# A change to a kernel

A Trainium2 kernel in Tile for eight cores. Each change is traced through the code before it is run; then its result is given, and at the end why.

## The inputs

From the reference program:

~~~python
D_MODEL = 2048
BATCH = 1
SEQ = 256
DEPTH = 2
CHUNK = 64
Q_BLOCK = 128
N_MIXERS = 2
N_ATTN_LAYERS = (DEPTH + 1) // 2
N_GDN_LAYERS = DEPTH // 2
RMS_EPS = 1e-6
DIFF_HEADS = D_MODEL // 256
DIFF_HEAD_DIM = 128
DIFF_QK_DIM = 2 * DIFF_HEADS * DIFF_HEAD_DIM
DIFF_V_DIM = DIFF_HEADS * 2 * DIFF_HEAD_DIM
LAMBDA_STD = 0.1
GDN_HEAD_DIM = 128
GDN_QK_HEADS = D_MODEL // 128
GDN_V_HEADS = 2 * GDN_QK_HEADS
GDN_REPEAT = GDN_V_HEADS // GDN_QK_HEADS
GDN_KEY_DIM = GDN_QK_HEADS * GDN_HEAD_DIM
GDN_VALUE_DIM = GDN_V_HEADS * GDN_HEAD_DIM
GDN_CONV = 4
GDN_IN_DIM = 2 * GDN_KEY_DIM + 2 * GDN_VALUE_DIM + 2 * GDN_V_HEADS
D_FF = ((8 * D_MODEL // 3 + 127) // 128) * 128
FFN_CONV = 3
kernel_name = 'hybrid_diffattn_gdn_convffn'
~~~

The reference program's inputs, by name, type and shape, before any split over the cores:

~~~text
x: bfloat16 [1, 256, 2048]
mixer_norm: bfloat16 [2, 2048]
ffn_norm: bfloat16 [2, 2048]
diff_w_qkv: bfloat16 [1, 2048, 6144]
diff_q_norm: bfloat16 [1, 128]
diff_k_norm: bfloat16 [1, 128]
diff_lambda_q1: bfloat16 [1, 128]
diff_lambda_k1: bfloat16 [1, 128]
diff_lambda_q2: bfloat16 [1, 128]
diff_lambda_k2: bfloat16 [1, 128]
diff_subln: bfloat16 [1, 256]
diff_w_o: bfloat16 [1, 2048, 2048]
gdn_w_in: bfloat16 [1, 2048, 12352]
gdn_conv_w: bfloat16 [1, 4, 8192]
gdn_A_log: bfloat16 [1, 32]
gdn_dt_bias: bfloat16 [1, 32]
gdn_norm: bfloat16 [1, 128]
gdn_w_out: bfloat16 [1, 4096, 2048]
ffn_w_up: bfloat16 [2, 2048, 11008]
ffn_conv_w: bfloat16 [2, 3, 11008]
ffn_conv_b: bfloat16 [2, 11008]
ffn_w_down: bfloat16 [2, 5504, 2048]
~~~

## The kernel

This version passes the check below. Parts that the changes do not touch are left out, as marked.

~~~python
import numpy as np
import ml_dtypes
from concourse import mybir
import concourse.bass as bass
A = mybir.AluOpType
F = mybir.ActivationFunctionType
BF = mybir.dt.bfloat16
FH = mybir.dt.float16
FP = mybir.dt.float32
X_ = mybir.AxisListType.X
AXES = ("core_a", "core_b", "hbm")
def input_shard_spec():
    return {
        "diff_w_o": (None, None, AXES),
        "ffn_w_down": (None, None, AXES),
        "gdn_w_out": (None, None, AXES),
        "ffn_norm": (None, AXES),
    }
def _consts():
    j = np.arange(128)[:, None]
    i = np.arange(128)[None, :]
    us = (j < i).astype(np.float32)
    ui = (j <= i).astype(np.float32)
    m32 = -((j // 32 == i // 32) & (j < i)).astype(np.float32)
    o64 = ((j // 64 == i // 64) & (j // 32 < i // 32)).astype(np.float32)
    o128 = (j // 64 < i // 64).astype(np.float32)
    cb = np.concatenate([np.eye(128), us, ui, m32, m32.T, o64.T, o128.T], axis=1).astype(ml_dtypes.bfloat16)
    cf = np.concatenate([np.eye(128), ui, np.ones((128, 128))], axis=1).astype(np.float32)
    pos = np.arange(256)
    dist = np.abs(pos[:, None] - pos[None, :]).astype(np.float32)
    ok = (pos[None, :] // 64) <= (pos[:, None] // 64)
    tabs = []
    for h in range(8):
        t = np.where(ok, -(2.0 ** (-(h + 1))) * dist, -1e30)
        tabs.append(np.concatenate([t[:128, :128], t[128:, :]], axis=1))
    return cb, cf, np.stack(tabs).astype(ml_dtypes.bfloat16)
def kernel(tc, ins, outs):
    nc = tc.nc
    V, S, T, P = nc.vector, nc.scalar, nc.tensor, nc.gpsimd
    GRP = [list(range(8))]
# ... lines 41 to 50 left out
    def nosync(a, b):
        tc.add_manual_dep(a.ins, b.ins.name,
                          mybir.DependencyInfo(mybir.DependencyClass.NoSync, mybir.DependencyReason.DATA), reason="order")
    def table(name):
        p = S.preload_act_table_set(name)
        for u in tab["users"]:
            nosync(p, u)
        tab["pre"], tab["users"] = p, []
    def tact(*a, **k):
        i = S.activation(*a, **k)
        nosync(i, tab["pre"])
        tab["users"].append(i)
        return i
    def wdma(o, i):
        d = nc.sync.dma_start(out=o, in_=i)
        if gate[0] is not None:
            tc.add_manual_dep(d.ins, gate[0].ins.name,
                              mybir.DependencyInfo(mybir.DependencyClass.Sync, mybir.DependencyReason.DATA),
                              reason="gate")
    with tc.sbuf_pool(name="sb", bufs=1) as pool, tc.psum_pool(name="pp", bufs=1) as pp:
        def sb(name, shape, dt=BF):
            return pool.tile(shape, dt, name=name)
        def mmb(name, shape=(128, 512), dt=FP):
            return pp.tile(list(shape), dt, name=name, tag="mm", bufs=6)
        def smb(name, shape=(128, 512), dt=FP):
            return pp.tile(list(shape), dt, name=name, tag="sm", bufs=2)
# ... lines 77 to 79 left out
        WZ = sb("WZ", [128, 16, 512])
        UP = sb("UP", [128, 16, 1392])
        DN = sb("DN", [128, 6, 8, 256])
        BIG = sb("BIG", [128, 6, 8, 256])
        XT = sb("XT", [128, 2, 8, 256])
        wqkv = B1[:].rearrange("p (k c) -> p k c", k=16)
        xnat = B3[:, 0:4096].rearrange("p (t c) -> p t c", t=2)
        h0 = B3[:, 4096:8192].bitcast(FH).rearrange("p (k t) -> p k t", k=16)
        cb = sb("cb", [128, 7 * 128])
        cf = sb("cf", [128, 3 * 128], FP)
        bias = sb("bias", [128, 384])
        identb, us, ui, m32, m32t, o64t, o128t = [cb[:, i * 128:(i + 1) * 128] for i in range(7)]
        identf, utri, onesf = [cf[:, i * 128:(i + 1) * 128] for i in range(3)]
        identh = sb("identh", [128, 128], FH)
        onesb = sb("onesb", [128, 2])
        epst = sb("epst", [128, 1], FP)
# ... lines 96 to 99 left out
        V.memset(epst[:], 1e-6)
        nhalf = sb("nhalf", [128, 16], FP)
        V.memset(nhalf[:], -0.5)
        phalf = sb("phalf", [128, 16], FP)
        V.memset(phalf[:], 0.5)
        V0 = sb("V0", [16, 128])
        V1 = sb("V1", [15, 128])
        V2 = B2[0:16, 5120:5824]
        V3 = B2[0:4, 4096:5120]
        rows = lambda a: a.rearrange("(j p) -> j p", p=128)
        for c in range(2):
            for t in range(2):
# ... lines 112 to 124 left out
        for n, nm in enumerate(("q1", "k1", "q2", "k2")):
# ... lines 126 to 144 left out
        def load_up(l, parts=((0, 0), (0, 1), (0, 2), (0, 3), (0, 4), (1, 0), (1, 1), (1, 2), (1, 3), (1, 4))):
            d = ins["ffn_w_up"][l].rearrange("(r j p) c -> j p r c", p=128, j=2)
            u = UP[:].rearrange("p (r j) c -> j p r c", j=2)
            for j, rg in parts:
                if rg == 4:
                    wdma(u[j][:, :, 688:752], d[j][:, :, bass.ds(pid * 688 + 6128, 64)])
                    continue
                rs = slice(rg * 2, rg * 2 + 2)
                wdma(u[j][:, rs, 0:688], d[j][:, rs, bass.ds(pid * 688, 688)])
                wdma(u[j][:, rs, 752:1392], d[j][:, rs, bass.ds(pid * 688 + 5504, 640)])
        def load_dn(l, pieces=(0, 1, 2, 3, 4, 5)):
            d = ins["ffn_w_down"][l].rearrange("(r q) c -> r q c", q=688)
            for t in pieces:
                if t == 5:
                    wdma(DN[16:64, 5, :, :], d[:, 640:688, :].rearrange("r p c -> p r c"))
                    continue
                for rg in range(2):
                    rs = slice(rg * 4, rg * 4 + 4)
                    wdma(DN[:, t, rs, :], d[rs, t * 128:(t + 1) * 128, :].rearrange("r p c -> p r c"))
# ... lines 164 to 166 left out
        C1 = sb("C1", [128, 15], FP)
# ... lines 168 to 174 left out
        dno = [0]
        def dsb(shape, dt=BF):
            n = int(np.prod(shape)) * (2 if dt == FP else 1)
            v = dnf[:, dno[0]:dno[0] + n]
            dno[0] += n
            if dt != BF:
                v = v.bitcast(dt)
            return v
# ... lines 183 to 293 left out
        on = dsb([512]).rearrange("p (a b) -> p a b", a=2)
# ... lines 295 to 324 left out
        wqk = B3[:].rearrange("p (k c) -> p k c", k=16)
        wv = B1[:, 0:8192].rearrange("p (k c) -> p k c", k=16)
# ... lines 327 to 329 left out
        def load_small():
            with nc.allow_non_contiguous_dma("gates"):
                wdma(wba[:, :, 0:4], win[:, :, bass.ds(pid * 4 + 12288, 4)])
                wdma(wba[:, :, 4:8], win[:, :, bass.ds(pid * 4 + 12320, 4)])
                wdma(adt[:, 0, :], ins["gdn_A_log"][0:1, bass.ds(pid * 4, 4)].partition_broadcast(128))
                wdma(adt[:, 1, :], ins["gdn_dt_bias"][0:1, bass.ds(pid * 4, 4)].partition_broadcast(128))
        def load_qk():
            for kg in range(4):
                ks = slice(kg * 4, kg * 4 + 4)
                for n in range(2):
                    wdma(wqk[:, ks, n * 256:(n + 1) * 256], win[:, ks, bass.ds(pid * 256 + n * 2048, 256)])
        def load_v(kgs=(0, 1, 2, 3)):
            for kg in kgs:
                ks = slice(kg * 4, kg * 4 + 4)
                wdma(wv[:, ks, :], win[:, ks, bass.ds(pid * 512 + 4096, 512)])
        def load_z():
            for kg in range(4):
                ks = slice(kg * 4, kg * 4 + 4)
                wdma(WZ[:, ks, :], win[:, ks, bass.ds(pid * 512 + 8192, 512)])
        def load_wout():
            for kg in range(4):
                wdma(wout[:, kg * 8:kg * 8 + 8, :], wout_d[:, kg * 8:kg * 8 + 8, :])
        def hook_a(i):
            gate[0] = i
            load_up(0, ((1, 1), (1, 2)))
        def hook_up0(i):
            gate[0] = i
            load_up(0, ((1, 3), (1, 4)))
            load_dn(0)
            load_small()
        def hook_b(i):
            gate[0] = i
            load_qk()
            load_v((0, 1))
        xo = sb("xo", [128, 2, 256], FP)
        xg = sb("xg", [128, 2, 256])
        xog = sb("xog", [128, 2, 256], FP)
# ... lines 367 to 369 left out
        stsum = sb("stsum", [128, 2], FP)
        rT = sb("rT", [128, 2], FP)
        rB = sb("rB", [128, 256], FP)
        def mix_down(nm, ktiles, gcol, first, early_a=None, early_b=None, hook=None):
            pst = smb("pst" + nm)
            pms = [mmb("pd%s%d" % (nm, m), (128, 256)) for m in range(2)]
            seen = [0, 0]
            tot = [sum(1 for q in ktiles if q[0] == m) for m in range(2)]
            with tc.collective(replica_groups=GRP, shared_outs=[XT[:, 0], XT[:, 1], stall[:]], sems=3) as cc:
                if first:
                    for m in range(2):
                        for t in range(2):
                            T.matmul(pms[m][:, t * 128:(t + 1) * 128], xown[:, t, m * 128:(m + 1) * 128], identb,
                                     start=(t == 0), stop=False, skip_group_check=True)
                def flush(m):
                    pm = pms[m]
                    if first:
                        V.tensor_scalar(xg[:, m, :], pm[:], gcol[m], None, op0=A.mult)
                    else:
                        V.scalar_tensor_tensor(xg[:, m, :], pm[:], gcol[m], xog[:, m, :], op0=A.mult, op1=A.add)
                    cc.remote_dma_broadcast_einops(XT[:, m], xg[:, m, :], remote_sem=cc.sems[m], repeat="R p f -> S p R f")
                    if first:
                        S.activation(xo[:, m, :], pm[:], F.Copy)
                    else:
                        V.tensor_tensor(xo[:, m, :], pm[:], xo[:, m, :], op=A.add)
                    S.activation(sq[:, m, :], xo[:, m, :], F.Square)
                for (m, w, a, ts_) in ktiles:
                    i_ = T.matmul(pms[m][:, ts_], w[:, m * 128:(m + 1) * 128], a, start=(seen[m] == 0 and not first),
                             stop=(seen[m] == tot[m] - 1), skip_group_check=True)
                    if hook and m == 0 and seen[m] == 0:
                        hook(i_)
                    seen[m] += 1
                    if seen[m] == tot[m]:
                        flush(m)
                cc.wait_inc(cc.sems[0], 16, acquire=[XT[:, 0]])
                if early_a:
                    early_a()
                for m in range(2):
                    for t in range(2):
                        T.matmul(pst[:, t:t + 1], sq[:, m, t * 128:(t + 1) * 128], onesb[:, 0:1],
                                 start=(m == 0 and t == 0), stop=(m == 1 and t == 1), skip_group_check=True)
                V.tensor_copy(st[:], pst[:, 0:2])
                cc.remote_dma_broadcast_einops(stall[:], st[:], remote_sem=cc.sems[2], repeat="R p f -> S p R f")
                if early_b:
                    early_b()
                cc.wait_inc(cc.sems[1], 16, acquire=[XT[:, 1]])
                cc.wait_inc(cc.sems[2], 16, acquire=[stall[:]])
        def next_xog(gcol):
            for m in range(2):
                S.activation(xog[:, m, :], xo[:, m, :], F.Copy, scale=gcol[m])
        def rstd_tok(hook=None):
            i_ = V.tensor_reduce(stsum[:], stall[:].rearrange("p r t -> p t r"), X_, A.add)
            if hook:
                hook(i_)
            V.tensor_scalar(stsum[:], stsum[:], 1.0 / 2048, 1e-6, op0=A.mult, op1=A.add)
            P.tensor_tensor(rT[:], stsum[:], nhalf[:, 0:2], op=A.pow)
        def rstd_row(nm):
            pr = smb("pr" + nm)
            for t in range(2):
                T.matmul(pr[:, t * 128:(t + 1) * 128], rT[:, t:t + 1].broadcast_to([128, 128]), identf,
                         start=(t == 0), stop=(t == 1), skip_group_check=True)
            S.activation(rB[:], pr[:, 0:256], F.Copy)
        ub = sb("ub", [128, 2, 2, 258], FH)
        tb = sb("tb", [128, 2, 2, 256], FH)
        tc1 = sb("tc1", [128, 2, 2, 256], FH)
        tc0 = sb("tc0", [128, 2, 2, 256], FH)
        V.memset(ub[:, :, :, 0:2], 0.0)
        act = sb("act", [128, 6, 256])
        sil = sb("sil", [128, 2, 256])
        class Up:
            def __init__(self, l, nm):
                self.l, self.nm = l, nm
                self.banks = None
            def run(self, t, j):
# ... lines 444 to 448 left out
                for r in range(8):
                    k = r * 2 + j
                    for s in range(2 if t < 5 else 1):
                        lh = UP[:, k, s * 752 + t * 128: s * 752 + (t + 1) * 128] if t < 5 else UP[:, k, 624:752]
                        i_ = T.matmul(bank[:, s * 256:(s + 1) * 256], lh, XT[:, j, r, :],
                                      start=(j == 0 and r == 0 and s == 0), stop=(j == 1 and r == 7),
                                      skip_group_check=True)
            def early_a(self):
                self.run(0, 0)
            def early_b(self):
                for t in range(1, 6):
                    self.run(t, 0)
            def finish(self, hook=None):
                with tc.collective(replica_groups=GRP,
                                   shared_outs=[BIG[:, t] if t < 5 else BIG[0:64, t] for t in range(6)], sems=6) as cc:
# ... lines 464 to 507 left out
        def dn_tiles():
            r_ = []
            for t in range(6):
                for r in range(8):
                    sl = slice(0, 128) if t < 5 else slice(0, 64)
                    r_.append((DN[sl, t, r, :], BIG[sl, t, r, :]))
            return r_
        ALL = slice(0, 256)
        def dn_seq():
            ts_ = dn_tiles()
            return [(m, w, a, ALL) for m in range(2) for (w, a) in ts_]
# ... lines 519 to 522 left out
        up0 = Up(0, "f0")
        table("silu_and_others")
        mix_down("a", [(m, wo[:, r * 2 + j, :], BIG[:, j, r, :], ALL) for m in range(2) for j in range(2) for r in range(8)],
                 [C1[:, 8:9], C1[:, 9:10]], True, up0.early_a, up0.early_b, hook_a)
        up0.finish(hook_up0)
        next_xog(g1)
        korder = [r * 2 + j for j in range(2) for r in range(8)]
        xk = lambda k: XT[:, k % 2, k // 2, :]
        pair = {}
        def pairmm(nm, w, c0, js):
            if nm not in pair:
                pair[nm] = mmb("pp" + nm)
            pm = pair[nm]
            for j in js:
                for r in range(8):
                    for s_ in range(2):
                        i_ = T.matmul(pm[:, s_ * 256:(s_ + 1) * 256], w[:, r * 2 + j, c0 + s_ * 128:c0 + (s_ + 1) * 128],
                                      XT[:, j, r, :], start=(j == 0 and r == 0 and s_ == 0), stop=(j == 1 and r == 7),
                                      skip_group_check=True)
            return i_
        mix_down("b", dn_seq(), g1, False,
                 lambda: pairmm("k", wqk, 256, [0]), lambda: pairmm("q", wqk, 0, [0]), hook_b)
        man.__exit__(None, None, None)
        pg = smb("pg")
        for n, k in enumerate(korder):
            for t in range(2):
                T.matmul(pg[:, t * 8:(t + 1) * 8], xk(k)[:, t * 128:(t + 1) * 128], wba[:, k, :],
                         start=(n == 0 and t == 0), stop=(n == 15), skip_group_check=True)
        pairmm("k", wqk, 256, [1])
        def hook_g(i):
            gate[0] = i
            load_v((2, 3))
            load_z()
            load_wout()
            load_up(1)
            load_dn(1)
        rstd_tok(hook_g)
        rstd_row("g")
        pairmm("q", wqk, 0, [1])
        table("natural_log_exp_and_others")
        bgf = BIG[:].rearrange("p a r c -> p (a r c)")
        De = bgf[:, 0:3072].bitcast(FP).rearrange("p (a b) -> p a b", a=4)
        mats = [bgf[:, 3072 + i * 1024: 4096 + i * 1024].rearrange("p (m c) -> p m c", m=8) for i in range(8)]
        b3o = [0]
        def gsb(*shape):
            n = int(np.prod(shape))
            v = B3[:, b3o[0]:b3o[0] + n]
            b3o[0] += n
            if len(shape) == 2:
                return v.rearrange("p (a b) -> p a b", a=shape[0])
            return v.rearrange("p (a b c) -> p a b c", a=shape[0], b=shape[1])
        gu = sb("gu", [128, 2, 260], FH)
        V.memset(gu[:, :, 0:3], 0.0)
        qk = sb("qk", [128, 4, 256])
        Dm = sb("Dm", [128, 4, 384], FH)
        og = mats[5].rearrange("p (t h) c -> p t h c", t=2)
        ogT = mats[6].rearrange("p (t h) c -> p t (h c)", t=2)
        zz = gsb(2, 512)
        vv = gsb(4, 256)
        KK = gsb(2, 384)
        QK = gsb(2, 384)
        KD = gsb(4, 128)
        QD = gsb(4, 384)
        vs = gsb(2, 4, 128)
        uu = gsb(2, 4, 128)
        r1 = gsb(4, 128)
        N_, NT = mats[0], mats[1]
        def conv_pre(pm, n):
            V.tensor_tensor(gu[:, :, 3:259], pm[:].rearrange("p (s c) -> p s c", s=2),
                            rB[:].unsqueeze(1).broadcast_to([128, 2, 256]), op=A.mult)
            a3, a2, a1, a0 = tb[:, 0], tc1[:, 0], tb[:, 1], tc1[:, 1]
            for s_ in range(2):
                S.activation(a3[:, s_], gu[:, s_, 3:259], F.Copy, scale=C3[:, n + s_, 3:4])
                V.tensor_scalar(a1[:, s_], gu[:, s_, 1:257], C3[:, n + s_, 1:2], None, op0=A.mult)
                S.activation(a2[:, s_], gu[:, s_, 2:258], F.Copy, scale=C3[:, n + s_, 2:3])
                V.tensor_scalar(a0[:, s_], gu[:, s_, 0:256], C3[:, n + s_, 0:1], None, op0=A.mult)
            V.tensor_tensor(a1, a1, a0, op=A.add)
            V.tensor_tensor(a3, a3, a2, op=A.add)
            V.tensor_tensor(tc0[:, (n // 2) % 2], a3, a1, op=A.add)
            return tc0[:, (n // 2) % 2]
        gy = sb("gy", [128, 2, 8], FP)
        for t in range(2):
            V.tensor_scalar(gy[:, t, :], pg[:, t * 8:(t + 1) * 8], rT[:, t:t + 1], None, op0=A.mult)
        V.tensor_tensor(gy[:, :, 4:8], gy[:, :, 4:8], adt[:, 1:2, :].broadcast_to([128, 2, 4]), op=A.add)
        ge = sb("ge", [128, 2, 8], FP)
        V.tensor_scalar(ge[:, :, 0:4], gy[:, :, 0:4], -80.0, None, op0=A.max)
        V.scalar_tensor_tensor(ge[:, :, 4:8], gy[:, :, 4:8], -1.0, gy[:, :, 4:8], op0=A.mult, op1=A.max)
        ea = sb("ea", [128, 4], FP)
        tact(ea[:], adt[:, 0, :], F.Exp)
        tact(ge[:], ge[:], F.Exp, scale=-1.0)
        V.tensor_scalar(gy[:, :, 4:8], gy[:, :, 4:8], 0.0, None, op0=A.max)
        V.tensor_scalar(ea[:], ea[:], -1.0, None, op0=A.mult)
        V.tensor_scalar(ge[:], ge[:], 1.0, None, op0=A.add)
        gs = sb("gs", [128, 2, 4], FP)
        tact(gs[:], ge[:, :, 4:8], F.Ln)
        beta = sb("beta", [128, 2, 4], FP)
        V.reciprocal(beta[:], ge[:, :, 0:4])
        V.tensor_tensor(gs[:], gs[:], gy[:, :, 4:8], op=A.add)
        V.tensor_tensor(gs[:], gs[:], ea[:].unsqueeze(1).broadcast_to([128, 2, 4]), op=A.mult)
        pG = smb("pG")
        T.matmul(pG[:, 0:4], utri, gs[:, 0, :], start=True, stop=True, skip_group_check=True)
        T.matmul(pG[:, 4:8], utri, gs[:, 1, :], start=False, stop=False, skip_group_check=True)
        T.matmul(pG[:, 4:8], onesf, gs[:, 0, :], start=False, stop=True, skip_group_check=True)
        Gt = sb("Gt", [128, 2, 4], FP)
        V.tensor_copy(Gt[:], pG[:, 0:8].rearrange("p (a b) -> p a b", b=4))
        ck = conv_pre(pair["k"], 2)
        pairmm("v0", wv, 0, [0])
        for hp in range(2):
            pb = mmb("pGb%d" % hp)
            for hh in range(2):
                h = hp * 2 + hh
                gb0 = gs[:, 0, h:h + 1].broadcast_to([128, 128])
                gb1 = gs[:, 1, h:h + 1].broadcast_to([128, 128])
                o = hh * 256
                T.matmul(pb[:, o:o + 256], gb0, cf[:, 128:384], start=(hh == 0), stop=False, skip_group_check=True)
                T.matmul(pb[:, o + 128:o + 256], gb1, utri, start=False, stop=True, skip_group_check=True)
                V.tensor_scalar(De[:, h, 0:256], pb[:, o:o + 256], Gt[:, 0, h:h + 1], 0.0, op0=A.subtract, op1=A.min)
                V.tensor_scalar(De[:, h, 256:384], pb[:, o + 128:o + 256], Gt[:, 1, h:h + 1], 0.0, op0=A.subtract, op1=A.min)
        tact(Dm[:], De, F.Exp)
        table("silu_and_others")
        pls = smb("pls")
        gsq = sil
        def qk_fin(c, n):
            tact(qk[:, n:n + 2, :], c, F.Silu)
            V.tensor_tensor(gsq[:], qk[:, n:n + 2, :], qk[:, n:n + 2, :], op=A.mult)
        def qk_stat(n):
            for s_ in range(2):
                for t in range(2):
                    T.matmul(pls[:, t * 4 + n + s_:t * 4 + n + s_ + 1], gsq[:, s_, t * 128:(t + 1) * 128], onesb[:, 0:1],
                             start=(n == 2 and s_ == 0 and t == 0), stop=(n == 0 and s_ == 1 and t == 1), skip_group_check=True)
        qk_fin(ck, 2)
        pairmm("v0", wv, 0, [1])
        qk_stat(2)
        KKb = []
        for hq in range(2):
            pk = mmb("pkk%d" % hq)
            T.matmul(pk[:, 0:256], qk[:, 2 + hq, 0:128], qk[:, 2 + hq, :], start=True, stop=True)
            T.matmul(pk[:, 256:384], qk[:, 2 + hq, 128:256], qk[:, 2 + hq, 128:256], start=True, stop=True)
            KKb.append(pk)
        ls = sb("ls", [128, 2, 4], FP)
        lr = sb("lr", [128, 2, 4], FP)
        ri = sb("ri", [128, 2, 2], FP)
        cj = sb("cj", [128, 2, 4], FP)
        pls3 = pls[:, 0:8].rearrange("p (a b) -> p a b", b=4)
        nh4 = nhalf[:, 0:4].rearrange("p (a b) -> p a b", b=2)
        rk2 = sb("rk2", [128, 2, 2], FP)
        V.tensor_scalar(ls[:, :, 2:4], pls3[:, :, 2:4], 1e-6, None, op0=A.add)
        V.reciprocal(rk2[:], ls[:, :, 2:4])
        P.tensor_tensor(lr[:, :, 2:4], ls[:, :, 2:4], nh4, op=A.pow)
        for hq in range(2):
            V.tensor_tensor(cj[:, :, 2 * hq:2 * hq + 2], beta[:, :, 2 * hq:2 * hq + 2],
                            rk2[:, :, hq:hq + 1].broadcast_to([128, 2, 2]), op=A.mult)
        for hq in range(2):
            pk = KKb[hq]
            V.tensor_tensor(KK[:, hq, 0:128], pk[:, 0:128], us, op=A.mult)
            V.tensor_tensor(KK[:, hq, 256:384], pk[:, 256:384], us, op=A.mult)
            S.activation(KK[:, hq, 128:256], pk[:, 128:256], F.Copy)
            for h in (2 * hq, 2 * hq + 1):
                for b, c0 in ((0, 0), (1, 256)):
                    V.scalar_tensor_tensor(N_[:, b * 4 + h, :], KK[:, hq, c0:c0 + 128], cj[:, b, h:h + 1],
                                           Dm[:, h, c0:c0 + 128], op0=A.mult, op1=A.mult)
        zb = []
        fillers = []
        for w_ in range(2):
            for k2 in range(8):
                def f_(w_=w_, k2=k2):
                    if w_ == 0 and k2 == 0:
                        pair["v1"] = mmb("ppv1")
                    j, pm = w_, pair["v1"]
                    for s_ in range(2):
                        T.matmul(pm[:, s_ * 256:(s_ + 1) * 256], wv[:, k2 * 2 + j, 256 + s_ * 128:256 + (s_ + 1) * 128],
                                 XT[:, j, k2, :], start=(j == 0 and k2 == 0 and s_ == 0), stop=(j == 1 and k2 == 7),
                                 skip_group_check=True)
                fillers.append(f_)
        def v_fin(p):
            c = conv_pre(pair["v%d" % p], 4 + 2 * p)
            tact(vv[:, 2 * p:2 * p + 2, :], c, F.Silu)
        def v_tr(p):
            pt = smb("ptv%d" % p, (128, 512), BF)
            for s_ in range(2):
                for t in range(2):
                    T.transpose(pt[:, (t * 2 + s_) * 128:(t * 2 + s_ + 1) * 128], vv[:, 2 * p + s_, t * 128:(t + 1) * 128], identb)
            for t in range(2):
                V.tensor_scalar(vs[:, t, 2 * p:2 * p + 2, :], pt[:, t * 256:(t + 1) * 256].rearrange("p (a b) -> p a b", a=2),
                                ri[:, t, p:p + 1], None, op0=A.mult)
        zfill = []
        for t in range(2):
            for n, k in enumerate(korder):
                def f_(t=t, n=n, k=k):
                    if n == 0:
                        zb.append(mmb("pz%d" % t))
                    T.matmul(zb[t][:], xk(k)[:, t * 128:(t + 1) * 128], WZ[:, k, :], start=(n == 0), stop=(n == 15))
                    if n == 15:
                        tact(zz[:, t, :], zb[t][:], F.Silu, scale=rT[:, t:t + 1])
                zfill.append(f_)
        def fill(n, q_):
            for _ in range(min(n, len(q_))):
                q_.pop(0)()
# ... lines 721 to 729 left out
        V.tensor_tensor(Xa[0], N_, bc(m32), op=A.mult)
        S.activation(NT, pnt[:].rearrange("p (m c) -> p m c", m=8), F.Copy)
        V.tensor_tensor(XTa[0], NT, bc(m32t), op=A.mult)
        V.tensor_tensor(Sa, Xa[0], bc(identb), op=A.add)
        cnt = [0]
        def mm8(lhs, rhs, evac, nf=0, q_=None):
            for g in range(2):
                cnt[0] += 1
                pm = mmb("nw%d" % cnt[0])
                for m in range(4):
                    T.matmul(pm[:, m * 128:(m + 1) * 128], lhs[:, g * 4 + m, :], rhs[:, g * 4 + m, :], start=True, stop=True)
                evac(g, pm[:].rearrange("p (m c) -> p m c", m=4))
        def cp(dst):
            return lambda g, p: S.activation(dst[:, g * 4:g * 4 + 4, :], p, F.Copy)
        def cpv(dst):
            return lambda g, p: V.tensor_copy(dst[:, g * 4:g * 4 + 4, :], p)
        def acc(dst, src, op=A.add):
            return lambda g, p: V.tensor_tensor(dst[:, g * 4:g * 4 + 4, :], src[:, g * 4:g * 4 + 4, :], p, op=op)
        ck = conv_pre(pair["q"], 0)
        qk_fin(ck, 0)
        cur = 0
        for rnd in range(4):
            a, at, b, bt = Xa[cur], XTa[cur], Xa[1 - cur], XTa[1 - cur]
            mm8(a, at, cp(bt))
            if rnd < 3:
                mm8(at, a, cp(b))
            fill(4, fillers)
            mm8(bt, Sa, acc(Sa, Sa))
            if rnd == 0:
                v_fin(0)
                qk_stat(0)
                QKb = []
                for hq in range(2):
                    pk = mmb("pqk%d" % hq)
                    T.matmul(pk[:, 0:256], qk[:, 2 + hq, 0:128], qk[:, hq, :], start=True, stop=True)
                    T.matmul(pk[:, 256:384], qk[:, 2 + hq, 128:256], qk[:, hq, 128:256], start=True, stop=True)
                    V.tensor_tensor(QK[:, hq, 0:128], pk[:, 0:128], ui, op=A.mult)
                    S.activation(QK[:, hq, 128:256], pk[:, 128:256], F.Copy)
                    V.tensor_tensor(QK[:, hq, 256:384], pk[:, 256:384], ui, op=A.mult)
                V.tensor_tensor(ri[:], ls[:, :, 2:4], lr[:, :, 2:4], op=A.mult)
                V.tensor_scalar(ls[:, :, 0:2], pls3[:, :, 0:2], 1e-6, None, op0=A.add)
                P.tensor_tensor(lr[:, :, 0:2], ls[:, :, 0:2], nh4, op=A.pow)
            if rnd == 2:
                v_tr(0)
            cur = 1 - cur
        fill(99, fillers)
        pst_ = smb("pstT", (128, 1024), BF)
        for m in range(8):
            T.transpose(pst_[:, m * 128:(m + 1) * 128], Sa[:, m, :], identb)
        S.activation(STa, pst_[:].rearrange("p (m c) -> p m c", m=8), F.Copy)
        v_fin(1)
        NO, E = Xa[0], XTa[0]
        NO2, E2 = NT, XTa[1]
        V.tensor_tensor(NO, NT, bc(o64t), op=A.mult)
        V.tensor_tensor(NO2, NT, bc(o128t), op=A.mult)
# ... lines 785 to 791 left out
        for hq in range(2):
            P.tensor_tensor(KD[:, hq * 2:hq * 2 + 2, :], KK[:, hq:hq + 1, 128:256].broadcast_to([128, 2, 128]),
                            Dm[:, hq * 2:hq * 2 + 2, 128:256], op=A.mult)
        mm8(NO2, D2, cp(E2))
        for hq in range(2):
            V.tensor_tensor(QD[:, hq * 2:hq * 2 + 2, :], QK[:, hq:hq + 1, :].broadcast_to([128, 2, 384]),
                            Dm[:, hq * 2:hq * 2 + 2, :], op=A.mult)
        fill(4, zfill)
        mm8(D2T, E2, acc(D2, D2, A.subtract))
        TT = D2
        fill(4, zfill)
        hs = lambda p, h: p[:, h * 128:(h + 1) * 128]
        def scale_u(b, pw):
            for h in range(4):
                if h % 2 == 0:
                    V.tensor_scalar(uu[:, b, h, :], hs(pw, h), cj[:, b, h:h + 1], None, op0=A.mult)
                else:
                    S.activation(uu[:, b, h, :], hs(pw, h), F.Copy, scale=cj[:, b, h:h + 1])
        pw = mmb("pw0")
        for h in range(4):
            T.matmul(hs(pw, h), TT[:, h, :], vs[:, 0, h, :], start=True, stop=True)
        scale_u(0, pw)
        fill(4, zfill)
        pw1 = mmb("pw1")
        for h in range(4):
            T.matmul(hs(pw1, h), KD[:, h, :], uu[:, 0, h, :], start=True, stop=True)
        V.tensor_tensor(r1, vs[:, 1], pw1[:].rearrange("p (m c) -> p m c", m=4), op=A.subtract)
        po_ = [mmb("po0"), mmb("po1")]
        for h in range(4):
            T.matmul(hs(po_[0], h), QD[:, h, 0:128], uu[:, 0, h, :], start=True, stop=True)
        fill(4, zfill)
        pw2 = mmb("pw2")
        for h in range(4):
            T.matmul(hs(pw2, h), TT[:, 4 + h, :], r1[:, h, :], start=True, stop=True)
        scale_u(1, pw2)
        so = sb("so", [128, 2, 4], FP)
        q2 = sb("q2", [128, 2, 4], FP)
        of = sb("of", [128, 2, 4], FP)
        q3 = sb("q3", [128, 2, 4], FP)
        for hq in range(2):
            V.tensor_scalar(q2[:, :, hq * 2:hq * 2 + 2], lr[:, :, hq:hq + 1].broadcast_to([128, 2, 2]), 128.0 ** -0.5, None,
                            op0=A.mult)
        V.tensor_tensor(q3[:], q2[:], q2[:], op=A.mult)
        V.tensor_scalar(q3[:], q3[:], 1.0 / 128, None, op0=A.mult)
        def out_norm(t):
            for h in range(4):
                S.activation(junk[:, 0:128], hs(po_[t], h), F.Square, accum_out=so[:, t, h:h + 1])
            V.tensor_tensor(of[:, t, :], q3[:, t, :], so[:, t, :], op=A.mult)
            V.tensor_scalar(of[:, t, :], of[:, t, :], 1e-6, None, op0=A.add)
            P.tensor_tensor(of[:, t, :], of[:, t, :], nhalf[:, 0:4], op=A.pow)
            V.tensor_tensor(of[:, t, :], of[:, t, :], q2[:, t, :], op=A.mult)
        BG = BIG[:].rearrange("p a r c -> p (a r c)")[:, 0:8192].rearrange("p (t r f) -> p t r f", t=2, r=8)
        with tc.collective(replica_groups=GRP, shared_outs=[BG[:, t] for t in range(2)], sems=2) as cc:
            def out_send(t):
                pt = smb("ptog%d" % t, (128, 512), BF)
                for h in range(4):
                    V.scalar_tensor_tensor(og[:, t, h, :], hs(po_[t], h), of[:, t, h:h + 1], hs(zz[:, t], h), op0=A.mult, op1=A.mult)
                for h in range(4):
                    T.transpose(hs(pt, h), og[:, t, h, :], identb)
                V.tensor_scalar(ogT[:, t, :], pt[:], C1[:, 14:15], None, op0=A.mult)
                cc.remote_dma_broadcast_einops(BG[:, t], ogT[:, t, :], remote_sem=cc.sems[t], repeat="R p f -> S p R f")
            out_norm(0)
            fill(99, zfill)
            for h in range(4):
                T.matmul(hs(po_[1], h), QD[:, h, 128:256], uu[:, 0, h, :], start=True, stop=False)
                T.matmul(hs(po_[1], h), QD[:, h, 256:384], uu[:, 1, h, :], start=False, stop=True)
            out_send(0)
            out_norm(1)
            out_send(1)
            for t in range(2):
                cc.wait_inc(cc.sems[t], 16, acquire=[BG[:, t]])
# ... lines 863 to 890 left out
~~~

## The check

Each version is built for the chip and then run in the instruction-level simulator with its race detector on. The run must end, and the outputs must be finite and agree with the reference within bounds. A version can fail by a data race, a semaphore race, a deadlock, NaN or inf, wrong values, a read of memory that it has not written, or a refusal by the build. The simulator fills memory that was never written with NaN and refuses most reads of bytes that still belong to an earlier tile. Tile gives a tile its slot at its first write; tiles of one tag take their slots in the order in which the code first writes them, while other ready work may be reordered; a deadlock over slots is found when the kernel is built.

## Change 1, to the kernel above

~~~diff
--- before.py
+++ after.py
@@ -24,7 +24,7 @@
     m32 = -((j // 32 == i // 32) & (j < i)).astype(np.float32)
     o64 = ((j // 64 == i // 64) & (j // 32 < i // 32)).astype(np.float32)
     o128 = (j // 64 < i // 64).astype(np.float32)
-    cb = np.concatenate([np.eye(128), us, ui, m32, m32.T, o64.T, o128.T], axis=1).astype(ml_dtypes.bfloat16)
+    cb = np.concatenate([np.eye(128), us, -30000.0 * (j > i), m32, m32.T, o64.T, o128.T], axis=1).astype(ml_dtypes.bfloat16)
     cf = np.concatenate([np.eye(128), ui, np.ones((128, 128))], axis=1).astype(np.float32)
     pos = np.arange(256)
     dist = np.abs(pos[:, None] - pos[None, :]).astype(np.float32)
@@ -88,7 +88,7 @@
         cb = sb("cb", [128, 7 * 128])
         cf = sb("cf", [128, 3 * 128], FP)
         bias = sb("bias", [128, 384])
-        identb, us, ui, m32, m32t, o64t, o128t = [cb[:, i * 128:(i + 1) * 128] for i in range(7)]
+        identb, us, negm, m32, m32t, o64t, o128t = [cb[:, i * 128:(i + 1) * 128] for i in range(7)]
         identf, utri, onesf = [cf[:, i * 128:(i + 1) * 128] for i in range(3)]
         identh = sb("identh", [128, 128], FH)
         onesb = sb("onesb", [128, 2])
@@ -100,8 +100,8 @@
         V.memset(epst[:], 1e-6)
         nhalf = sb("nhalf", [128, 16], FP)
         V.memset(nhalf[:], -0.5)
-        phalf = sb("phalf", [128, 16], FP)
-        V.memset(phalf[:], 0.5)
+        one1 = sb("one1", [128, 1], FP)
+        V.memset(one1[:], 1.0)
         V0 = sb("V0", [16, 128])
         V1 = sb("V1", [15, 128])
         V2 = B2[0:16, 5120:5824]
@@ -360,7 +360,6 @@
         def hook_b(i):
             gate[0] = i
             load_qk()
-            load_v((0, 1))
         xo = sb("xo", [128, 2, 256], FP)
         xg = sb("xg", [128, 2, 256])
         xog = sb("xog", [128, 2, 256], FP)
@@ -370,7 +369,7 @@
         stsum = sb("stsum", [128, 2], FP)
         rT = sb("rT", [128, 2], FP)
         rB = sb("rB", [128, 256], FP)
-        def mix_down(nm, ktiles, gcol, first, early_a=None, early_b=None, hook=None):
+        def mix_down(nm, ktiles, gcol, first, early_a=None, early_b=None, hook=None, hook_at=0):
             pst = smb("pst" + nm)
             pms = [mmb("pd%s%d" % (nm, m), (128, 256)) for m in range(2)]
             seen = [0, 0]
@@ -396,7 +395,7 @@
                 for (m, w, a, ts_) in ktiles:
                     i_ = T.matmul(pms[m][:, ts_], w[:, m * 128:(m + 1) * 128], a, start=(seen[m] == 0 and not first),
                              stop=(seen[m] == tot[m] - 1), skip_group_check=True)
-                    if hook and m == 0 and seen[m] == 0:
+                    if hook and m == 0 and seen[m] == hook_at:
                         hook(i_)
                     seen[m] += 1
                     if seen[m] == tot[m]:
@@ -426,9 +425,10 @@
         def rstd_row(nm):
             pr = smb("pr" + nm)
             for t in range(2):
-                T.matmul(pr[:, t * 128:(t + 1) * 128], rT[:, t:t + 1].broadcast_to([128, 128]), identf,
+                i_ = T.matmul(pr[:, t * 128:(t + 1) * 128], rT[:, t:t + 1].broadcast_to([128, 128]), identf,
                          start=(t == 0), stop=(t == 1), skip_group_check=True)
             S.activation(rB[:], pr[:, 0:256], F.Copy)
+            return i_
         ub = sb("ub", [128, 2, 2, 258], FH)
         tb = sb("tb", [128, 2, 2, 256], FH)
         tc1 = sb("tc1", [128, 2, 2, 256], FH)
@@ -529,7 +529,8 @@
         korder = [r * 2 + j for j in range(2) for r in range(8)]
         xk = lambda k: XT[:, k % 2, k // 2, :]
         pair = {}
-        def pairmm(nm, w, c0, js):
+        def pairmm(nm, w, c0, js, first=False):
+            f_ = None
             if nm not in pair:
                 pair[nm] = mmb("pp" + nm)
             pm = pair[nm]
@@ -539,29 +540,30 @@
                         i_ = T.matmul(pm[:, s_ * 256:(s_ + 1) * 256], w[:, r * 2 + j, c0 + s_ * 128:c0 + (s_ + 1) * 128],
                                       XT[:, j, r, :], start=(j == 0 and r == 0 and s_ == 0), stop=(j == 1 and r == 7),
                                       skip_group_check=True)
-            return i_
+                        f_ = f_ or i_
+            return f_ if first else i_
         mix_down("b", dn_seq(), g1, False,
-                 lambda: pairmm("k", wqk, 256, [0]), lambda: pairmm("q", wqk, 0, [0]), hook_b)
+                 lambda: pairmm("k", wqk, 256, [0]), lambda: pairmm("q", wqk, 0, [0]), hook_b, 40)
         man.__exit__(None, None, None)
         pg = smb("pg")
         for n, k in enumerate(korder):
             for t in range(2):
                 T.matmul(pg[:, t * 8:(t + 1) * 8], xk(k)[:, t * 128:(t + 1) * 128], wba[:, k, :],
                          start=(n == 0 and t == 0), stop=(n == 15), skip_group_check=True)
-        pairmm("k", wqk, 256, [1])
         def hook_g(i):
             gate[0] = i
-            load_v((2, 3))
+            load_v()
             load_z()
             load_wout()
             load_up(1)
             load_dn(1)
         rstd_tok(hook_g)
-        rstd_row("g")
+        lastr = rstd_row("g")
+        nosync(pairmm("k", wqk, 256, [1], True), lastr)
         pairmm("q", wqk, 0, [1])
         table("natural_log_exp_and_others")
         bgf = BIG[:].rearrange("p a r c -> p (a r c)")
-        De = bgf[:, 0:3072].bitcast(FP).rearrange("p (a b) -> p a b", a=4)
+        sgf = bgf[:, 11264:12288].bitcast(FP)
         mats = [bgf[:, 3072 + i * 1024: 4096 + i * 1024].rearrange("p (m c) -> p m c", m=8) for i in range(8)]
         b3o = [0]
         def gsb(*shape):
@@ -574,7 +576,7 @@
         gu = sb("gu", [128, 2, 260], FH)
         V.memset(gu[:, :, 0:3], 0.0)
         qk = sb("qk", [128, 4, 256])
-        Dm = sb("Dm", [128, 4, 384], FH)
+        Dm = sb("Dm", [128, 4, 384])
         og = mats[5].rearrange("p (t h) c -> p t h c", t=2)
         ogT = mats[6].rearrange("p (t h) c -> p t (h c)", t=2)
         zz = gsb(2, 512)
@@ -586,6 +588,7 @@
         vs = gsb(2, 4, 128)
         uu = gsb(2, 4, 128)
         r1 = gsb(4, 128)
+        dg = mats[0].rearrange("p (t h) c -> p t h c", t=2)
         N_, NT = mats[0], mats[1]
         def conv_pre(pm, n):
             V.tensor_tensor(gu[:, :, 3:259], pm[:].rearrange("p (s c) -> p s c", s=2),
@@ -610,48 +613,56 @@
         ea = sb("ea", [128, 4], FP)
         tact(ea[:], adt[:, 0, :], F.Exp)
         tact(ge[:], ge[:], F.Exp, scale=-1.0)
+        tact(ge[:], ge[:], F.Ln, bias=one1[:])
         V.tensor_scalar(gy[:, :, 4:8], gy[:, :, 4:8], 0.0, None, op0=A.max)
         V.tensor_scalar(ea[:], ea[:], -1.0, None, op0=A.mult)
-        V.tensor_scalar(ge[:], ge[:], 1.0, None, op0=A.add)
         gs = sb("gs", [128, 2, 4], FP)
-        tact(gs[:], ge[:, :, 4:8], F.Ln)
-        beta = sb("beta", [128, 2, 4], FP)
-        V.reciprocal(beta[:], ge[:, :, 0:4])
-        V.tensor_tensor(gs[:], gs[:], gy[:, :, 4:8], op=A.add)
+        V.tensor_tensor(gs[:], ge[:, :, 4:8], gy[:, :, 4:8], op=A.add)
         V.tensor_tensor(gs[:], gs[:], ea[:].unsqueeze(1).broadcast_to([128, 2, 4]), op=A.mult)
         pG = smb("pG")
         T.matmul(pG[:, 0:4], utri, gs[:, 0, :], start=True, stop=True, skip_group_check=True)
         T.matmul(pG[:, 4:8], utri, gs[:, 1, :], start=False, stop=False, skip_group_check=True)
         T.matmul(pG[:, 4:8], onesf, gs[:, 0, :], start=False, stop=True, skip_group_check=True)
         Gt = sb("Gt", [128, 2, 4], FP)
-        V.tensor_copy(Gt[:], pG[:, 0:8].rearrange("p (a b) -> p a b", b=4))
+        V.tensor_tensor(Gt[:], pG[:, 0:8].rearrange("p (a b) -> p a b", b=4), ge[:, :, 0:4], op=A.add)
         ck = conv_pre(pair["k"], 2)
-        pairmm("v0", wv, 0, [0])
+        pbs = []
         for hp in range(2):
             pb = mmb("pGb%d" % hp)
+            pbs.append(pb)
             for hh in range(2):
                 h = hp * 2 + hh
-                gb0 = gs[:, 0, h:h + 1].broadcast_to([128, 128])
-                gb1 = gs[:, 1, h:h + 1].broadcast_to([128, 128])
                 o = hh * 256
-                T.matmul(pb[:, o:o + 256], gb0, cf[:, 128:384], start=(hh == 0), stop=False, skip_group_check=True)
-                T.matmul(pb[:, o + 128:o + 256], gb1, utri, start=False, stop=True, skip_group_check=True)
-                V.tensor_scalar(De[:, h, 0:256], pb[:, o:o + 256], Gt[:, 0, h:h + 1], 0.0, op0=A.subtract, op1=A.min)
-                V.tensor_scalar(De[:, h, 256:384], pb[:, o + 128:o + 256], Gt[:, 1, h:h + 1], 0.0, op0=A.subtract, op1=A.min)
-        tact(Dm[:], De, F.Exp)
-        table("silu_and_others")
+                T.matmul(pb[:, o:o + 256], gs[:, 0, h:h + 1].broadcast_to([128, 128]), cf[:, 128:384], start=(hh == 0),
+                         stop=False, skip_group_check=True)
+                T.matmul(pb[:, o + 128:o + 256], gs[:, 1, h:h + 1].broadcast_to([128, 128]), utri, start=False, stop=False,
+                         skip_group_check=True)
+                T.matmul(pb[:, o:o + 128], identb, negm, start=False, stop=(hh == 1), skip_group_check=True)
         pls = smb("pls")
         gsq = sil
+        ls = sb("ls", [128, 2, 4], FP)
+        lsl = sb("lsl", [128, 2, 4], FP)
+        lr = sb("lr", [128, 2, 2], FP)
+        ri = sb("ri", [128, 2, 2], FP)
+        pls3 = pls[:, 0:8].rearrange("p (a b) -> p a b", b=4)
         def qk_fin(c, n):
-            tact(qk[:, n:n + 2, :], c, F.Silu)
+            cc_ = tc1[:, 0]
+            sg3 = sgf.rearrange("p (a b) -> p a b", a=2)
+            V.tensor_scalar(cc_, c, -80.0, None, op0=A.max)
+            tact(sg3, cc_, F.Exp, scale=-1.0)
+            tact(sg3, sg3, F.Ln, bias=one1[:])
+            tact(cc_, sg3, F.Exp, scale=-1.0)
+            V.tensor_tensor(qk[:, n:n + 2, :], c, cc_, op=A.mult)
             V.tensor_tensor(gsq[:], qk[:, n:n + 2, :], qk[:, n:n + 2, :], op=A.mult)
         def qk_stat(n):
             for s_ in range(2):
                 for t in range(2):
                     T.matmul(pls[:, t * 4 + n + s_:t * 4 + n + s_ + 1], gsq[:, s_, t * 128:(t + 1) * 128], onesb[:, 0:1],
                              start=(n == 2 and s_ == 0 and t == 0), stop=(n == 0 and s_ == 1 and t == 1), skip_group_check=True)
+            V.tensor_scalar(ls[:, :, n:n + 2], pls3[:, :, n:n + 2], 1e-6, None, op0=A.add)
+            tact(lsl[:, :, n:n + 2], ls[:, :, n:n + 2], F.Ln)
         qk_fin(ck, 2)
-        pairmm("v0", wv, 0, [1])
+        pairmm("v0", wv, 0, [0])
         qk_stat(2)
         KKb = []
         for hq in range(2):
@@ -659,28 +670,30 @@
             T.matmul(pk[:, 0:256], qk[:, 2 + hq, 0:128], qk[:, 2 + hq, :], start=True, stop=True)
             T.matmul(pk[:, 256:384], qk[:, 2 + hq, 128:256], qk[:, 2 + hq, 128:256], start=True, stop=True)
             KKb.append(pk)
-        ls = sb("ls", [128, 2, 4], FP)
-        lr = sb("lr", [128, 2, 4], FP)
-        ri = sb("ri", [128, 2, 2], FP)
-        cj = sb("cj", [128, 2, 4], FP)
-        pls3 = pls[:, 0:8].rearrange("p (a b) -> p a b", b=4)
-        nh4 = nhalf[:, 0:4].rearrange("p (a b) -> p a b", b=2)
-        rk2 = sb("rk2", [128, 2, 2], FP)
-        V.tensor_scalar(ls[:, :, 2:4], pls3[:, :, 2:4], 1e-6, None, op0=A.add)
-        V.reciprocal(rk2[:], ls[:, :, 2:4])
-        P.tensor_tensor(lr[:, :, 2:4], ls[:, :, 2:4], nh4, op=A.pow)
+        nG = sb("nG", [128, 2, 4], FP)
         for hq in range(2):
-            V.tensor_tensor(cj[:, :, 2 * hq:2 * hq + 2], beta[:, :, 2 * hq:2 * hq + 2],
-                            rk2[:, :, hq:hq + 1].broadcast_to([128, 2, 2]), op=A.mult)
+            V.scalar_tensor_tensor(nG[:, :, 2 * hq:2 * hq + 2], Gt[:, :, 2 * hq:2 * hq + 2], -1.0,
+                                   lsl[:, :, 2 + hq:3 + hq].broadcast_to([128, 2, 2]), op0=A.mult, op1=A.subtract)
+        tact(ri[:], lsl[:, :, 2:4], F.Exp, scale=0.5)
         for hq in range(2):
             pk = KKb[hq]
             V.tensor_tensor(KK[:, hq, 0:128], pk[:, 0:128], us, op=A.mult)
             V.tensor_tensor(KK[:, hq, 256:384], pk[:, 256:384], us, op=A.mult)
-            S.activation(KK[:, hq, 128:256], pk[:, 128:256], F.Copy)
-            for h in (2 * hq, 2 * hq + 1):
-                for b, c0 in ((0, 0), (1, 256)):
-                    V.scalar_tensor_tensor(N_[:, b * 4 + h, :], KK[:, hq, c0:c0 + 128], cj[:, b, h:h + 1],
-                                           Dm[:, h, c0:c0 + 128], op0=A.mult, op1=A.mult)
+            S.activation(KK[:, hq, 128:256], pk[:, 128:256], F.Copy, scale=-1.0)
+            pb = pbs[hq]
+            for hh in range(2):
+                h = 2 * hq + hh
+                tact(Dm[:, h, 0:256], pb[:, hh * 256:(hh + 1) * 256], F.Exp, bias=nG[:, 0, h:h + 1])
+            for hh in range(2):
+                T.matmul(pb[:, hh * 256 + 128:(hh + 1) * 256], identb, negm, start=False, stop=True, skip_group_check=True)
+            for hh in range(2):
+                h = 2 * hq + hh
+                tact(Dm[:, h, 256:384], pb[:, hh * 256 + 128:(hh + 1) * 256], F.Exp, bias=nG[:, 1, h:h + 1])
+            for b, c0 in ((0, 0), (1, 256)):
+                V.tensor_tensor(N_[:, b * 4 + 2 * hq:b * 4 + 2 * hq + 2, :],
+                                KK[:, hq:hq + 1, c0:c0 + 128].broadcast_to([128, 2, 128]),
+                                Dm[:, 2 * hq:2 * hq + 2, c0:c0 + 128], op=A.mult)
+        pairmm("v0", wv, 0, [1])
         zb = []
         fillers = []
         for w_ in range(2):
@@ -743,32 +756,34 @@
             return lambda g, p: S.activation(dst[:, g * 4:g * 4 + 4, :], p, F.Copy)
         def cpv(dst):
             return lambda g, p: V.tensor_copy(dst[:, g * 4:g * 4 + 4, :], p)
+        def cpm(dst):
+            return lambda g, p: (cp(dst) if g == 0 else cpv(dst))(g, p)
         def acc(dst, src, op=A.add):
             return lambda g, p: V.tensor_tensor(dst[:, g * 4:g * 4 + 4, :], src[:, g * 4:g * 4 + 4, :], p, op=op)
         ck = conv_pre(pair["q"], 0)
         qk_fin(ck, 0)
+        qk_stat(0)
+        tact(lr[:], lsl[:, :, 0:2], F.Exp, scale=-0.5)
+        table("silu_and_others")
         cur = 0
         for rnd in range(4):
             a, at, b, bt = Xa[cur], XTa[cur], Xa[1 - cur], XTa[1 - cur]
             mm8(a, at, cp(bt))
             if rnd < 3:
-                mm8(at, a, cp(b))
+                mm8(at, a, cpm(b))
             fill(4, fillers)
             mm8(bt, Sa, acc(Sa, Sa))
             if rnd == 0:
                 v_fin(0)
-                qk_stat(0)
                 QKb = []
                 for hq in range(2):
                     pk = mmb("pqk%d" % hq)
                     T.matmul(pk[:, 0:256], qk[:, 2 + hq, 0:128], qk[:, hq, :], start=True, stop=True)
                     T.matmul(pk[:, 256:384], qk[:, 2 + hq, 128:256], qk[:, hq, 128:256], start=True, stop=True)
-                    V.tensor_tensor(QK[:, hq, 0:128], pk[:, 0:128], ui, op=A.mult)
-                    S.activation(QK[:, hq, 128:256], pk[:, 128:256], F.Copy)
-                    V.tensor_tensor(QK[:, hq, 256:384], pk[:, 256:384], ui, op=A.mult)
-                V.tensor_tensor(ri[:], ls[:, :, 2:4], lr[:, :, 2:4], op=A.mult)
-                V.tensor_scalar(ls[:, :, 0:2], pls3[:, :, 0:2], 1e-6, None, op0=A.add)
-                P.tensor_tensor(lr[:, :, 0:2], ls[:, :, 0:2], nh4, op=A.pow)
+                    if hq:
+                        S.activation(QK[:, hq, :], pk[:, 0:384], F.Copy)
+                    else:
+                        V.tensor_copy(QK[:, hq, :], pk[:, 0:384])
             if rnd == 2:
                 v_tr(0)
             cur = 1 - cur
@@ -801,29 +816,30 @@
         TT = D2
         fill(4, zfill)
         hs = lambda p, h: p[:, h * 128:(h + 1) * 128]
-        def scale_u(b, pw):
-            for h in range(4):
-                if h % 2 == 0:
-                    V.tensor_scalar(uu[:, b, h, :], hs(pw, h), cj[:, b, h:h + 1], None, op0=A.mult)
-                else:
-                    S.activation(uu[:, b, h, :], hs(pw, h), F.Copy, scale=cj[:, b, h:h + 1])
         pw = mmb("pw0")
         for h in range(4):
             T.matmul(hs(pw, h), TT[:, h, :], vs[:, 0, h, :], start=True, stop=True)
-        scale_u(0, pw)
-        fill(4, zfill)
         pw1 = mmb("pw1")
         for h in range(4):
-            T.matmul(hs(pw1, h), KD[:, h, :], uu[:, 0, h, :], start=True, stop=True)
-        V.tensor_tensor(r1, vs[:, 1], pw1[:].rearrange("p (m c) -> p m c", m=4), op=A.subtract)
+            T.matmul(hs(pw1, h), identb, vs[:, 1, h, :], start=(h == 0), stop=False, skip_group_check=True)
+        def cp2(dst, pw):
+            V.tensor_copy(dst[:, 0:2, :], pw[:, 0:256].rearrange("p (m c) -> p m c", m=2))
+            S.activation(dst[:, 2:4, :], pw[:, 256:512].rearrange("p (m c) -> p m c", m=2), F.Copy)
+        cp2(uu[:, 0], pw)
+        fill(4, zfill)
+        for h in range(4):
+            T.matmul(hs(pw1, h), KD[:, h, :], uu[:, 0, h, :], start=False, stop=True, skip_group_check=True)
+        cp2(r1, pw1)
         po_ = [mmb("po0"), mmb("po1")]
         for h in range(4):
             T.matmul(hs(po_[0], h), QD[:, h, 0:128], uu[:, 0, h, :], start=True, stop=True)
+        for h in range(4):
+            T.matmul(hs(po_[1], h), QD[:, h, 128:256], uu[:, 0, h, :], start=(h == 0), stop=False, skip_group_check=True)
         fill(4, zfill)
         pw2 = mmb("pw2")
         for h in range(4):
             T.matmul(hs(pw2, h), TT[:, 4 + h, :], r1[:, h, :], start=True, stop=True)
-        scale_u(1, pw2)
+        cp2(uu[:, 1], pw2)
         so = sb("so", [128, 2, 4], FP)
         q2 = sb("q2", [128, 2, 4], FP)
         of = sb("of", [128, 2, 4], FP)
@@ -842,20 +858,25 @@
             V.tensor_tensor(of[:, t, :], of[:, t, :], q2[:, t, :], op=A.mult)
         BG = BIG[:].rearrange("p a r c -> p (a r c)")[:, 0:8192].rearrange("p (t r f) -> p t r f", t=2, r=8)
         with tc.collective(replica_groups=GRP, shared_outs=[BG[:, t] for t in range(2)], sems=2) as cc:
+            def out_gate(t):
+                V.tensor_tensor(og[:, t], po_[t][:].rearrange("p (h c) -> p h c", h=4),
+                                zz[:, t].rearrange("p (h c) -> p h c", h=4), op=A.mult)
             def out_send(t):
-                pt = smb("ptog%d" % t, (128, 512), BF)
+                pt = smb("ptog%d" % t)
                 for h in range(4):
-                    V.scalar_tensor_tensor(og[:, t, h, :], hs(po_[t], h), of[:, t, h:h + 1], hs(zz[:, t], h), op0=A.mult, op1=A.mult)
+                    V.tensor_scalar(dg[:, t, h, :], identb, of[:, t, h:h + 1], None, op0=A.mult)
                 for h in range(4):
-                    T.transpose(hs(pt, h), og[:, t, h, :], identb)
-                V.tensor_scalar(ogT[:, t, :], pt[:], C1[:, 14:15], None, op0=A.mult)
+                    T.matmul(hs(pt, h), og[:, t, h, :], dg[:, t, h, :], start=True, stop=True)
+                V.tensor_scalar(ogT[:, t, 0:256], pt[:, 0:256], C1[:, 14:15], None, op0=A.mult)
+                S.activation(ogT[:, t, 256:512], pt[:, 256:512], F.Copy, scale=C1[:, 14:15])
                 cc.remote_dma_broadcast_einops(BG[:, t], ogT[:, t, :], remote_sem=cc.sems[t], repeat="R p f -> S p R f")
             out_norm(0)
             fill(99, zfill)
+            out_gate(0)
             for h in range(4):
-                T.matmul(hs(po_[1], h), QD[:, h, 128:256], uu[:, 0, h, :], start=True, stop=False)
-                T.matmul(hs(po_[1], h), QD[:, h, 256:384], uu[:, 1, h, :], start=False, stop=True)
+                T.matmul(hs(po_[1], h), QD[:, h, 256:384], uu[:, 1, h, :], start=False, stop=True, skip_group_check=True)
             out_send(0)
+            out_gate(1)
             out_norm(1)
             out_send(1)
             for t in range(2):
~~~

### Trace

1. Hunks in order.
 - `cb` slot 2 becomes `negm`, -30000 where j > i. `phalf` becomes `one1`.
 - `hook_b` drops `load_v`; `hook_g` loads all of it. `mix_down` gains `hook_at`, 40 for "b".
 - `rstd_row` returns its last matmul; `pairmm("k",…,[1])` moves after it with a NoSync edge.
 - `De` goes; `sgf` takes BIG columns 11264:12288. `Dm` becomes bf16. `dg` is a view of `mats[0]`.
 - Gates use Exp and Ln; `Gt` takes in -ln(beta). `pb` tiles gain a mask matmul and stay live longer.
 - `qk_fin` builds silu from Exp and Ln; `qk_stat` adds `ls` and `lsl`; `nG`, `ri` and `lr` follow. KK's middle block is negated.
 - `cpm`, earlier `qk_stat(0)`, QK unmasked.
 - `scale_u` goes; `pw1` is seeded with `vs[:,1]`; `po_[1]` starts early.
 - Output: `out_gate`, diagonal `dg` matmuls, and a split ogT evacuation.

2. Hook position. `dn_seq` gives 48 entries with m = 0, so `seen[0] == 40` occurs once and `gate[0]` is set. Call "a" keeps `hook_at=0`. `load_qk` is still traced before `early_a` reads `wqk`. `load_v()` in `hook_g` is traced before the first `pairmm("v0", …)`. Both have their writers.

3. NoSync direction. `nosync(a, b)` is used as `nosync(p, u)` for a table preload after its users, so a follows b. Here the first k matmul of half j = 1 follows `lastr`, traced earlier. No cycle appears from the printed edges.

4. Is the decay algebra right? `ge` becomes ln(1+exp(-y)), so `Gt` columns hold G - ln(beta). `nG` = -Gt - ln(k²) = -G + ln(beta) - ln(k²). Thus `Dm` = exp(G_i - G_j)·beta/k², which carries the old `cj`, and the partition index j matches the old per-partition `cj`. KD and QD then carry `cj`, so unscaled `uu` is consistent. The negated KK middle makes `pw1` equal vs1 - KD·u. The values agree.

5. Masking. `T.matmul(pb[:, o:o + 128], identb, negm, …)` adds -30000 where j > i, so Exp gives 0, not inf. Columns 128:256 are first read unmasked for block 0 against 1, then masked and read again with `nG[:, 1]`. That second matmul has start=False on columns whose bits earlier matmuls set, so it accumulates, as the Trainium skill's PSUM page states. For hh = 1 no matmul has start; the bits were cleared by hh = 0's first_mm over the whole bank, so it overwrites.

6. Finite values in `qk_fin`: the input is clamped at -80, and exp(80) is about 5.5e34. `cc_` is fp16 and holds at least -80. `sgf` is 512 fp32, viewed as 2×256. `mats[7]` ends at 3072 + 8·1024 = 11264, where `sgf` starts, and BIG has 12288 columns. It overlaps no other view printed.

7. Slots of "mm" (6). First writes: ppk, ppq, pGb0, pGb1, ppv0, pkk0, pkk1. pkk1 needs a seventh, and ppk is freed by `conv_pre(pair["k"], 2)`, traced earlier and needing no later T instruction. The pGb banks are freed by the last `Dm` Exp. Their inputs need `qk_stat(2)`, which is traced before the pkk matmuls and needs none of their slots. Later, of pw0, pw1, po0, po1, pw2 and a pz bank, at most five are live together, since pw0 is freed by `cp2(uu[:, 0], pw)`. "sm": pls frees after the earlier `qk_stat(0)`, no later than before. No circular wait is seen.

8. `pw1` seed: `start=(h == 0)` clears the bank, the other three overwrite on clear bits, and KD then accumulates on the same columns. `po_[1]` does likewise: QD 128:256 first, QD 256:384 later. Correct.

9. Where does `dg` lie? `dg = mats[0]` is bgf columns 3072:4096, so `dg[:, 0]` is 3072:3584 and `dg[:, 1]` is 3584:4096. In the same BIG, `BG` is columns 0:8192 split as t, r, f, 4096 per t and 512 per r. So `BG[:, 0]` is 0:4096; rank 6's part is 3072:3584 and rank 7's is 3584:4096. Thus `dg[:, 0]` is exactly rank 6's landing zone and `dg[:, 1]` exactly rank 7's. By contrast `og` (8192:9216) and `ogT` (9216:10240) lie outside BG.

10. Does anything order these? `shared_outs=[BG[:, t] …]` opens the collective before `out_send(0)`. A peer may send its `ogT[:, 0]` into this core's `BG[:, 0]` with `cc.remote_dma_broadcast_einops(BG[:, t], …)` once this core is ready to receive. The local lines `V.tensor_scalar(dg[:, t, h, :], …)` and the matmul reading it run inside that block. The only receive wait is `cc.wait_inc(cc.sems[t], 16, acquire=[BG[:, t]])`, after both sends.

11. First trip, t = 0: core 6 may be ahead, so its 512 columns can land at 3072:3584 while this core's V writes `dg[:, 0]` or T reads it. This core's own later broadcast cannot hold core 6 back. Second trip, t = 1: this core has already sent `ogT[:, 0]`, and core 7's data may be in 3584:4096 or arriving, when V writes `dg[:, 1]` there. Local dependency tracking cannot order a remote core's DMA against these without the acquire, which comes later. If the dg write lands last, core 7's part of `BG[:, 0]` is lost to a diagonal matrix; if the DMA lands first or midway, `ogT[:, 1]` is wrong.

12. Could a readiness signal be held until the `dg` uses end? For t = 1 the acquire of `BG[:, 0]` follows the `dg[:, 1]` write in the code. Nothing printed makes peers wait for uses inside the block, and the entry can only cover earlier accesses such as those of `N_` in `mats[0]`. The question stays open only as to builder refusal, which no printed line shows.

13. Remaining: `pt` is now fp32 [128,512], one bank. The diagonal matmul og^T·diag gives the transpose with `of` applied per token, correct. QK loses `ui`, but `Dm` is zero there.

14. Weighing: arithmetic, slots and masks close. The one fault is `dg` inside `BG[:, 0]`, unordered against the peers' remote writes on every schedule. The forecast is a data race, with wrong values or a builder's objection as lesser possibilities.

Verdict before the run: it fails with a data race (chance of passing: 8 in 100).

### Result

The version failed with a data race.

~~~text
concourse.bass_interp.WorkerRaceCondition: Worker process crashed during simulation: 1 (exit code 1), 2 (exit code 1), 3 (exit code 1), 4 (exit code 1), 5 (exit code 1), 6 (exit code 1), 8 (exit code 1)
Worker 1 raised bass_rust.RaceCondition: Multi-core race on BIG_112: prior op issued by core 0, current op issued by core 6 (detected on core 0)
WRITE(BIG_112) without proper synchronization with prior op READ(BIG_112) which is core 0 PE instruction #1780, but this WRITE is only synchronized with core 0 PE instructions through #1686.
Prior Instruction I-1712 :  PE Matmult wait:S[DVE_88]>=209 out=[dt.float32@ptog0_1707_set:[[512, 128], [1, 128]]] in=[dt.bfloat16@BIG_112_set+3072:[[12288, 128], [1, 128]], dt.bfloat16@BIG_112_set+8192:[[12288, 128], [1, 128]]] start_tensor_calc=True stop_tensor_calc=True tile_size=(128, 128) tile_position=(0, 0) ldweights=False  update:S[PE_88]++1 layer=timed_kernel
Current Instruction I-1718 :  PL RemoteDMABroadcastHostgenTriggerAnt wait:S[monotonic_255]>=R[Pool_monotonic_255_cnt] out=[dt.bfloat16@BIG_112_set:[[12288, 128], [1, 4096]]] in=[dt.bfloat16@BIG_112_set+9216:[[12288, 128], [1, 512]]] contiguous_bytes=1024 remote_sem=107 remote_sem_name=collective_6_88 local_sem_update=SyncUpdate(sync_type='semaphore', id=131, ant_name='DMAHOSTGEN3_88', update_mode='sem-add-imm', update_value=16, update_reg=None) src_stride_d=0 src_stride_i=262144 src_stride_j=0 dst_stride_s=1024 dst_stride_i=262144 dst_stride_j=0 dim_i=128 dim_j=1 dst_shared=False cce=0 cce_dty [cut]
Prior Instruction Traceback:
File "kernel.py", line 878, in kernel
out_send(0)
File "kernel.py", line 869, in out_send
T.matmul(hs(pt, h), og[:, t, h, :], dg[:, t, h, :], start=True, stop=True)
~~~

## Why change 1 failed

Another version passed the same check. Against the failing version:

~~~diff
--- before.py
+++ after.py
@@ -588,7 +588,7 @@
         vs = gsb(2, 4, 128)
         uu = gsb(2, 4, 128)
         r1 = gsb(4, 128)
-        dg = mats[0].rearrange("p (t h) c -> p t h c", t=2)
+        dg = qk[:].rearrange("p a b -> p (a b)").rearrange("p (t h c) -> p t h c", t=2, h=4)
         N_, NT = mats[0], mats[1]
         def conv_pre(pm, n):
             V.tensor_tensor(gu[:, :, 3:259], pm[:].rearrange("p (s c) -> p s c", s=2),
~~~

The rule comes from the code and the message: inside this collective, which receives into `BG`, a local access to those bytes before the `acquire=` does not wait for the peers' writes, nor they for it, so nothing local may use those bytes before then. `dg = mats[0]` is BIG columns 3072:4096, inside `BG[:, 0]` at 0:4096. With 512 columns per rank, core 6 lands at 6·512 = 3072:3584, exactly `dg[:, 0]`, and core 7 at 3584:4096, exactly `dg[:, 1]`.

On core 0, `T.matmul(hs(pt, h), og[:, t, h, :], dg[:, t, h, :], …)` reads BIG at 3072 as PE #1780. Core 6's broadcast is ordered only after core 0's PE instructions through #1686, so its write can land before, during or after that read. The `cc.wait_inc` lines come after both sends and protect only later accesses.

The repair puts `dg` in `qk`: 2·4·128 = 1024 columns, all of [4, 256]. It is outside BIG, and its last printed reads are the `pqk` matmuls. That cures the overlap.

On a chip this would do harm (not run): core 0 writes `dg[:, 1]` in `out_send(1)` into the columns that core 7's first broadcast fills, without waiting, so either that slice or the diagonal can be lost.

The trace in hindsight. Steps 9 to 11 decided it: the column arithmetic, the rank 6 and rank 7 landing zones, and the late acquire all recount correctly, and the message names core 6 and the matmul reading `dg` at offset 3072. Step 6 is false where it says `sgf` "overlaps no other view printed": `BIG[0:64, t]` at t = 5 covers columns 10240:12288, hence 11264:12288; this caused no failure. One clause of step 11 is false: if the DMA lands first, the `dg[:, 1]` write comes after it, so core 7's part is lost but `ogT[:, 1]` is right; only a DMA that lands between that write and the matmul's read spoils `ogT[:, 1]`. Step 12's doubt is settled: the ready ordering reaches only PE #1686, before the read at #1780, and the build did not refuse. The second place, `dg[:, 1]` against core 7, is absent from the passing version, whose `dg` lies in `qk`.

To carry over. When a change puts scratch in a view of a buffer that a collective also receives into, compute each rank's landing columns and check that no local use between the collective's opening and the acquire falls on them.
